# A change to a kernel

A Trainium2 kernel in Tile. Each change is traced through the code before it is run; then its result is given, and at the end why.

## The inputs

From the reference program:

~~~python
D_MODEL = 2048
BATCH = 1
SEQ = 256
DEPTH = 2
N_EVEN = (DEPTH + 1) // 2
N_ODD = DEPTH // 2
RMS_EPS = 1e-6
NEG_BIG = -1e30
MLSTM_WIDTH = D_MODEL // 2
MLSTM_HEADS = 4
MLSTM_DV = MLSTM_WIDTH // MLSTM_HEADS
MLSTM_DK = MLSTM_DV // 2
MLSTM_CHUNK = 64
F_BIAS_INIT = 3.0
RNN_WIDTH = D_MODEL // 2
RNN_BLOCKS = 8
RNN_BLOCK = RNN_WIDTH // RNN_BLOCKS
CONV_WIDTH = 4
CONV_LEFT = 2
RGLRU_C = 8.0
IN_SIZES = (MLSTM_HEADS * MLSTM_DK,
            MLSTM_HEADS * MLSTM_DK,
            MLSTM_WIDTH,
            MLSTM_WIDTH,
            4 * MLSTM_HEADS,
            RNN_WIDTH,
            RNN_WIDTH)
IN_SPLITS = tuple(sum(IN_SIZES[:i + 1]) for i in range(len(IN_SIZES) - 1))
D_IN = sum(IN_SIZES)
ATTN_HEADS = 16
ATTN_DH = D_MODEL // ATTN_HEADS
DILATED_PATTERNS = ((128, 1), (512, 4), (2048, 16))
ATTN_BLOCK = 64
ALIBI_MAX_BIAS = 8.0
D_FF = ((8 * D_MODEL + 3 * 256 - 1) // (3 * 256)) * 256
kernel_name = 'hybrid_mlstm_rglru_dilated_encoder'
def setup_inputs(seed: int = 0) -> dict:
    key = jax.random.key(seed)
    ks = jax.random.split(key, 24)
    f32 = jnp.float32
    nrm = lambda k, shape, scale: scale * jax.random.normal(k, shape, f32)
    gain = lambda k, shape: 1.0 + nrm(k, shape, 0.02)
    gate_offset = jnp.repeat(jnp.array([0.0, F_BIAS_INIT, 0.0, F_BIAS_INIT], f32), MLSTM_HEADS)
    u = jax.random.uniform(ks[10], (N_EVEN, 2, RNN_WIDTH), f32, minval=0.9, maxval=0.999)
    a0 = u ** (1.0 / RGLRU_C)
    lam = jnp.log(a0) - jnp.log1p(-a0)
    return {
        'x': nrm(ks[0], (BATCH, SEQ, D_MODEL), 1.0),
        'e_norm': gain(ks[1], (N_EVEN, D_MODEL)),
        'e_w_in': nrm(ks[2], (N_EVEN, D_MODEL, D_IN), D_MODEL ** -0.5),
        'e_gate_b': gate_offset + nrm(ks[3], (N_EVEN, 4 * MLSTM_HEADS), 0.5),
        'e_conv_w': nrm(ks[4], (N_EVEN, CONV_WIDTH, RNN_WIDTH), 0.5),
        'e_conv_b': nrm(ks[5], (N_EVEN, RNN_WIDTH), 0.02),
        'e_rg_wa': nrm(ks[6], (N_EVEN, 2, RNN_BLOCKS, RNN_BLOCK, RNN_BLOCK), RNN_BLOCK ** -0.5),
        'e_rg_ba': nrm(ks[7], (N_EVEN, 2, RNN_WIDTH), 0.02),
        'e_rg_wx': nrm(ks[8], (N_EVEN, 2, RNN_BLOCKS, RNN_BLOCK, RNN_BLOCK), RNN_BLOCK ** -0.5),
        'e_rg_bx': nrm(ks[9], (N_EVEN, 2, RNN_WIDTH), 0.02),
        'e_rg_lam': lam,
        'e_head_g': gain(ks[11], (N_EVEN, MLSTM_WIDTH)),
        'e_w_out': nrm(ks[12], (N_EVEN, D_MODEL, D_MODEL), D_MODEL ** -0.5),
        'o_norm': gain(ks[13], (N_ODD, D_MODEL)),
        'o_w_qkv': nrm(ks[14], (N_ODD, D_MODEL, 3 * D_MODEL), D_MODEL ** -0.5),
        'o_w_o': nrm(ks[15], (N_ODD, D_MODEL, D_MODEL), D_MODEL ** -0.5),
        'f_norm': gain(ks[16], (DEPTH, D_MODEL)),
        'f_w1': nrm(ks[17], (DEPTH, D_MODEL, D_FF), D_MODEL ** -0.5),
        'f_w3': nrm(ks[18], (DEPTH, D_MODEL, D_FF), D_MODEL ** -0.5),
        'f_w2': nrm(ks[19], (DEPTH, D_FF, D_MODEL), D_FF ** -0.5),
        'final_norm': gain(ks[20], (D_MODEL,)),
    }
def setup_inputs(seed=0):
    import zlib
    import numpy as np
    out = dict(_drawn_inputs(seed))
    spreads = {}
    factors = {'e_rg_ba': 8.0,
     'e_rg_bx': 8.0,
     'e_head_g': 6.744,
     'o_norm': 7.309,
     'f_norm': 3.014,
     'final_norm': 2.882}
    for name, (base, spread) in spreads.items():
        noise = np.random.default_rng([zlib.crc32(name.encode()), seed]).standard_normal(out[name].shape)
        drawn = base * np.exp(spread * noise) if base else spread * noise
        out[name] = __import__('jax').numpy.asarray(drawn.astype(out[name].dtype))
    for name, factor in factors.items():
        out[name] = (out[name] * factor).astype(out[name].dtype)
    return out
~~~

## The kernel

This version passes the check below.

~~~python
from contextlib import ExitStack
import numpy as np
import concourse.bass as bass
import concourse.tile as tile
from concourse import mybir
from concourse._compat import with_exitstack
F32 = mybir.dt.float32
F32R = mybir.dt.float32r
AF = mybir.ActivationFunctionType
ALU = mybir.AluOpType
PSUM = bass.MemoryType.PSUM
D = 2048
S = 256
P = 128
KB = D // P
CW = 512
NCD = D // CW
MH = 4
DK = 128
DV = 256
RB = 8
AH = 16
DH = 128
UPS = ((0, 6), (6, 11))
EPS = 1e-6
BIG = 1e30
G_E, G_F0, G_O, G_F1 = 0, 16, 32, 48
C_W, C_B = 64, 96
C_BA, C_BX, C_LAM, C_HG = 104, 120, 136, 152
C_N = 160
RAW_BUFS = 4
SPLIT_BUFS = 4
AHEAD = 3
SLOTS = 8
SLOT = 2112
EV_BUFS = 6
M4_BUFS = 6
CONC = 3
LAG = 1
WARM = 9
RS0 = 9
ORDER = "v0 x0 x1 q0 v1 q1 o0 o1 g0 g1"
class Chunk:
    def __init__(self, evac):
        self.acc = None
        self.at_once = getattr(evac, "at_once", False)
        self.evac = evac
@with_exitstack
def trunk_kernel(ctx: ExitStack, tc: tile.TileContext, a, out):
    nc = tc.nc
    V, A, PE, GP, SP = nc.vector, nc.scalar, nc.tensor, nc.gpsimd, nc.sync
    const = ctx.enter_context(tc.tile_pool(name="const", bufs=1))
    rawp = ctx.enter_context(tc.tile_pool(name="rawp", bufs=RAW_BUFS))
    whp = ctx.enter_context(tc.tile_pool(name="whp", bufs=SPLIT_BUFS))
    wlp = ctx.enter_context(tc.tile_pool(name="wlp", bufs=SPLIT_BUFS))
    evp = ctx.enter_context(tc.tile_pool(name="evp", bufs=EV_BUFS))
    s8p = ctx.enter_context(tc.tile_pool(name="s8p", bufs=SLOTS))
    m4p = ctx.enter_context(tc.tile_pool(name="m4p", bufs=M4_BUFS))
    rbp = ctx.enter_context(tc.tile_pool(name="rbp", bufs=2))
    smp = ctx.enter_context(tc.tile_pool(name="smp", bufs=6))
    accp = ctx.enter_context(tc.tile_pool(name="accp", bufs=4, space=PSUM))
    tpp = ctx.enter_context(tc.tile_pool(name="tpp", bufs=2, space=PSUM))
    mxp = ctx.enter_context(tc.tile_pool(name="mxp", bufs=2, space=PSUM))
    ctx.enter_context(tc.manual_schedule())
    def slot(shape, dt=F32, name="s8"):
        t = s8p.tile([P, SLOT], dt, tag="s8", name=name)
        n = int(np.prod(shape))
        v = t[:, :n]
        if len(shape) == 1:
            return v
        pat = {2: "p (a b) -> p a b", 3: "p (a b c) -> p a b c", 4: "p (a b c d) -> p a b c d"}[len(shape)]
        return v.rearrange(pat, **dict(zip("abcd"[1:], shape[1:])))
    def m4(shape, name="m4", dt=F32):
        t = m4p.tile([P, 1024], dt, tag="m4", name=name)
        n = int(np.prod(shape))
        return t[:, :n].rearrange("p (a b) -> p a b", b=shape[1])
    def ev(name="ev"):
        return evp.tile([P, CW], F32, tag="ev", name=name)
    def tp(name="tp"):
        return tpp.tile([P, 2, 256], F32, tag="tp", name=name)
    def mx(name="mx"):
        return mxp.tile([P, CW], F32, tag="mx", name=name)
    held = {"mx": False}
    def lag():
        for _ in range(LAG):
            yield
    def take():
        while held["mx"]:
            yield
        held["mx"] = True
    def give():
        held["mx"] = False
    def sm(n, name="sm"):
        t = smp.tile([P, 32], F32, tag="sm", name=name)
        return t[:, :n]
    def bcast(ap_dram, n):
        return bass.AP(tensor=ap_dram.tensor, offset=ap_dram.offset, ap=[[0, P], [1, n]])
    gbias = const.tile([P, 16], F32, name="gbias")
    half = const.tile([P, 16], F32, name="half")
    cpk = const.tile([P, 192], F32, name="cpk")[:, :C_N]
    cst = const.tile([P, 3, P], F32, name="cst")
    ehr = const.tile([MH, MH, P], F32R, name="ehr")
    ident, upper, lower = cst[:, 0, :], cst[:, 1, :], cst[:, 2, :]
    ones = const.tile([P, P], F32, name="ones")
    xT = const.tile([P, KB, 2, S], F32R, name="xT")
    hgh = const.tile([P, 16], F32, name="hgh")[:, :RB]
    def transpose(o, i, n=P):
        PE.transpose(o, i, ident[:n, :n])
    def power(dst, src, n):
        GP.tensor_tensor(dst, src, half[:, :n], op=ALU.pow)
    items = []
    steps = []
    x_in = {}
    def load_xT(k0, n):
        i, r = divmod(k0, 8)
        if i not in x_in:
            x_in[i] = slot((8, S), name="xin")
        SP.dma_start(x_in[i][:, r:r + n, :], a["xT"][:, k0:k0 + n, :])
    def use_xT(kb):
        src = x_in[kb // 8][:, kb % 8, :]
        g = cpk[:, G_E + kb:G_E + kb + 1]
        A.mul(xT[:, kb, 0, :], src, g)
        V.scalar_tensor_tensor(
            xT[:, kb, 1, :], src, g, xT[:, kb, 0, :].bitcast(F32), op0=ALU.mult, op1=ALU.subtract
        )
    def wload(src, n):
        def load(t):
            if n < 4:
                m = 2 if n else 1
                for k in range(0, 4, m):
                    load_xT(4 * n + k, m)
                    SP.dma_start(t[:, k:k + m, :], src[:, k:k + m, :])
                return
            SP.dma_start(t, src)
        return load
    loaded = {}
    pos = {"load": 0, "split": 0}
    def emit_load():
        i = pos["load"]
        if i < len(items):
            t = rawp.tile([P, 4, CW], F32, tag="raw", name="raw")
            items[i](t)
            loaded[i] = t
            pos["load"] += 1
    splits = {}
    def emit_split(s):
        st = steps[s]
        it = st["item"]
        raw = loaded[it][:, 2 * st["half"]:2 * st["half"] + 2, :]
        hi = whp.tile([P, 2, CW], F32R, tag="wh", name="wh")
        lo = wlp.tile([P, 2, CW], F32R, tag="wl", name="wl")
        for k in (0, 1) if s < 2 else (slice(0, 2),):
            if s < 2:
                use_xT(2 * s + k)
            elif s < KB // 2:
                use_xT(2 * s)
                use_xT(2 * s + 1)
            A.copy(hi[:, k], raw[:, k])
            V.tensor_tensor(lo[:, k], raw[:, k], hi[:, k].bitcast(F32), op=ALU.subtract)
        splits[s] = (hi, lo)
        if st["last_half"]:
            loaded.pop(it)
            emit_load()
    def add_unit(src, ch, kb0, first, last, act):
        items.append(wload(src, len(items)))
        it = len(items) - 1
        for h in range(2):
            steps.append({
                "item": it, "half": h, "last_half": h == 1, "ch": ch, "kb": kb0 + 2 * h, "act": act,
                "first": first and h == 0, "last": last and h == 1, "wide": False, "before": None,
            })
    def add_chunk(src, n_kg, act, evac, kgs=None):
        ch = Chunk(evac)
        for j, kg in enumerate(kgs or range(n_kg)):
            add_unit(src[kg], ch, 4 * kg, j == 0, j == n_kg - 1, act)
        return ch
    def add_blocks(units):
        for i in range(0, len(units), 2):
            pair = []
            for src, act, evac in units[i:i + 2]:
                items.append(wload(src, len(items)))
                pair.append((len(items) - 1, Chunk(evac), act))
            for h in range(2):
                for it, ch, act in pair:
                    steps.append({
                        "item": it, "half": h, "last_half": h == 1, "ch": ch, "kb": 8 * h, "act": act,
                        "first": h == 0, "last": h == 1, "wide": True, "before": None,
                    })
    urgent, queue, active = [], [], []
    def advance(lst):
        for g in list(lst):
            try:
                next(g)
            except StopIteration:
                lst.remove(g)
    def run_tasks():
        advance(urgent)
        while queue and len(active) < CONC:
            active.append(queue.pop(0))
        advance(active)
    flags = set()
    def until(flag):
        n = 0
        while flag not in flags:
            run_tasks()
            n += 1
            assert n < 10000, flag
    def narrow(st, hi, lo, toks):
        for j in range(2):
            x2 = st["act"](st["kb"] + j)
            f, e = st["first"] and j == 0, st["last"] and j == 1
            for t in toks:
                xh, xl = (x2[:, i, t * P:(t + 1) * P] for i in range(2))
                acc = st["ch"].acc[t]
                PE.matmul(acc, xh, hi[:, j, :], start=f, stop=False)
                PE.matmul(acc, xh, lo[:, j, :], start=False, stop=False)
                PE.matmul(acc, xl, hi[:, j, :], start=False, stop=e)
    def emit_step(s):
        st = steps[s]
        if st["before"]:
            st["before"]()
        for f in range(s, min(s + AHEAD + 1, len(steps))):
            if f not in splits and f >= pos["split"]:
                emit_split(f)
                pos["split"] = f + 1
        ch = st["ch"]
        hi, lo = splits.pop(s)
        if ch.acc is None:
            ch.acc = [accp.tile([P, CW], F32, tag="acc", name="acc") for _ in range(1 if st["wide"] else 2)]
        if st["wide"]:
            acc = ch.acc[0]
            wh, wl = (w.rearrange("p a (b f) -> p (a b) f", f=P) for w in (hi, lo))
            for j in range(8):
                x2 = st["act"](st["kb"] + j)
                f, e = st["first"] and j == 0, st["last"] and j == 7
                PE.matmul(acc, wh[:, j, :], x2.rearrange("p a b -> p (a b)"), start=f, stop=False)
                PE.matmul(acc[:, :S], wl[:, j, :], x2[:, 0, :], start=False, stop=e)
        else:
            narrow(st, hi, lo, (0, 1))
        run_tasks()
        if st["last"]:
            g = ch.evac(ch)
            if ch.at_once:
                next(g, None)
            urgent.append(g)
    def act_x(kb):
        return xT[:, kb]
    cur = {}
    def split2(dst, src):
        A.copy(dst[:, 0, :], src)
        V.tensor_tensor(dst[:, 1, :], src, dst[:, 0, :].bitcast(F32), op=ALU.subtract)
    def join(acc, dst):
        A.copy(dst, acc[:, S:])
        V.tensor_tensor(dst, acc[:, :S], dst, op=ALU.add)
    def rstd_rows(r):
        dg = ev("dg")
        for t in range(2):
            V.tensor_scalar(dg[:, t * P:(t + 1) * P], ident, r[:, t:t + 1], None, op0=ALU.mult)
        yield
        yield from lag()
        yield from take()
        ps = mx("rbp")
        for t in range(2):
            PE.matmul(ps[:, t * P:(t + 1) * P], ones, dg[:, t * P:(t + 1) * P], start=True, stop=True)
        yield
        rb = rbp.tile([P, S], F32, tag="rb", name="rb")
        V.tensor_copy(rb, ps[:, :S])
        give()
        cur["rB"] = rb
    def norm_evac(n, gains, ssq, xt, last=False):
        def gen(ch):
            c0 = (n % 2) * CW
            xs = [xt[n // 2][:, t, c0:c0 + CW] for t in range(2)]
            for t in range(2):
                V.tensor_tensor(xs[t], ch.acc[t], xs[t], op=ALU.add)
            for t in range(2):
                j = ev("sqj")
                A.activation(j, xs[t], AF.Square, accum_out=ssq[:, t, n:n + 1])
            ch.acc = None
            if last:
                yield
                for t in range(2):
                    V.tensor_tensor(xs[t], xs[t], cur["fg"][:, n * CW:(n + 1) * CW], op=ALU.mult)
                if n == NCD - 2:
                    cur["part"] = const.tile([P, 2], F32, name="ssq_part")
                    V.tensor_reduce(cur["part"], ssq[:, :, :NCD - 1], axis=mybir.AxisListType.X, op=ALU.add)
                    V.tensor_scalar(cur["part"], cur["part"], D * EPS, None, op0=ALU.add)
                return
            yield
            for p in range(2):
                if p and n < NCD - 1:
                    yield
                ps = tp("nT")
                for k in range(2):
                    f0 = (2 * p + k) * P
                    for t in range(2):
                        transpose(ps[:, k, t * P:(t + 1) * P], xs[t][:, f0:f0 + P])
                for k in range(2):
                    kb = 4 * n + 2 * p + k
                    g = cpk[:, gains + kb:gains + kb + 1]
                    A.mul(xT[:, kb, 0, :], ps[:, k, :], g)
                    V.scalar_tensor_tensor(
                        xT[:, kb, 1, :], ps[:, k, :], g, xT[:, kb, 0, :].bitcast(F32),
                        op0=ALU.mult, op1=ALU.subtract,
                    )
            flags.add(f"xT{gains}_{n}")
            if n == NCD - 1:
                r = const.tile([P, 2], F32, name=f"rstd{gains}")
                V.tensor_reduce(r, ssq, axis=mybir.AxisListType.X, op=ALU.add)
                V.tensor_scalar(r, r, 1.0 / D, EPS, op0=ALU.mult, op1=ALU.add)
                power(r, r, 2)
                cur["rstd"] = r
                if gains == G_O:
                    yield
                    yield from rstd_rows(r)
                flags.add(f"rstd{gains}")
        gen.at_once = n == NCD - 1
        return gen
    def act_norm(gains):
        def act(kb):
            until(f"xT{gains}_{kb // 4}")
            return act_x(kb)
        return act
    rg = {}
    def rg_block(b):
        def gen(ch):
            if b == 0:
                rg["xc"] = slot((RB, S), name="xc")
            xc = rg["xc"][:, b, :]
            e = ev("xr")
            xp = e[:, :260]
            V.memset(e[:, 0:2], 0.0)
            V.memset(e[:, 258:260], 0.0)
            while "rstd_e" not in flags:
                yield
            join(ch.acc[0], e[:, 2:258])
            ch.acc = None
            V.tensor_tensor(e[:, 2:258], e[:, 2:258], cur["rB"], op=ALU.mult)
            yield
            w = cpk[:, C_W + 4 * b:C_W + 4 * b + 4]
            A.activation(
                xc, xp[:, 2:258], AF.Identity, bias=cpk[:, C_B + b:C_B + b + 1], scale=w[:, 2:3],
            )
            for j in (0, 1, 3):
                V.scalar_tensor_tensor(xc, xp[:, j:j + S], w[:, j:j + 1], xc, op0=ALU.mult, op1=ALU.add)
            if b == RB - 1:
                queue.append(rg_scans())
            yield
        return gen
    def rg_scans():
        while "gates" not in flags:
            yield
        rg["h"] = slot((RB, S), name="rgh")
        wts = [rg_weights(0)]
        for c in range(RB // 2):
            if c + 1 < RB // 2:
                wts.append(rg_weights(c + 1))
            yield from rg_scan(c, wts.pop(0))
    def rg_weights(c):
        wt = m4((8, P), name="rgw")
        GP.dma_start(wt, a["rgw"][c])
        return wt.rearrange("p (k d b) f -> p k d b f", k=2, d=2)
    def rg_scan(c, wt):
        xc = rg["xc"][:, 2 * c:2 * c + 2, :]
        s1, s2 = slot((2, 2, 2, S), name="rg1"), slot((2, 2, 2, S), name="rg2")
        ta, tt = s1[:, 0], s1[:, 1]
        tx, te = s2[:, 0], s2[:, 1]
        for b in range(2):
            for d in range(2):
                q = 8 * d + 2 * c + b
                ps = tp("rgp").rearrange("p a b -> p (a b)")
                for k in range(2):
                    PE.matmul(ps[:, k * S:(k + 1) * S], wt[:, k, d, b, :], xc[:, b, :], start=True, stop=True)
                th = ev("tha")
                A.activation(th[:, :S], ps[:, :S], AF.Tanh, scale=0.5, bias=rg["hb"][:, q:q + 1])
                A.activation(tx[:, d, b, :], ps[:, S:], AF.Tanh, scale=0.5, bias=rg["hb"][:, 16 + q:17 + q])
                yield
                A.activation(ta[:, d, b, :], th[:, :S], AF.Exp, scale=rg["hc"][:, q:q + 1], bias=rg["hc"][:, q:q + 1])
                A.activation(tt[:, d, b, :], th[:, :S], AF.Tanh, scale=rg["nhc"][:, q:q + 1], bias=rg["nhc"][:, q:q + 1])
                V.scalar_tensor_tensor(tx[:, d, b, :], tx[:, d, b, :], 1.0, xc[:, b, :], op0=ALU.add, op1=ALU.mult)
        yield
        A.square(te, ta)
        V.scalar_tensor_tensor(tt, te, 1.0, tt, op0=ALU.add, op1=ALU.mult)
        yield
        A.activation(tt, tt, AF.Sqrt, scale=0.25)
        yield
        V.tensor_tensor(tx, tx, tt, op=ALU.mult)
        for b in range(2):
            V.tensor_tensor_scan(
                rg["h"][:, 2 * c + b, :], ta[:, 0, b, :], tx[:, 0, b, :], 0.0, op0=ALU.mult, op1=ALU.add
            )
        yield
        for b in range(2):
            V.tensor_tensor_scan(
                te[:, 1, b, ::-1], ta[:, 1, b, ::-1], tx[:, 1, b, ::-1], 0.0, op0=ALU.mult, op1=ALU.add
            )
        hs = rg["h"][:, 2 * c:2 * c + 2, :]
        V.tensor_tensor(hs, hs, te[:, 1], op=ALU.add)
        flags.add(f"rgh{c}")
        yield
    def gr_block(b):
        def gen(ch):
            if b % 4 == 0:
                rg["g"] = m4((4, S), "gr")
            t = rg["g"]
            g = t[:, b % 4, :]
            join(ch.acc[0], g)
            ch.acc = None
            V.tensor_tensor(g, g, cur["rB"], op=ALU.mult)
            yield
            if b % 4 < 3:
                return
            yield
            A.activation(t, t, AF.Gelu_apprx_tanh)
            yield
            b0 = b - 3
            while not {f"rgh{b0 // 2}", f"rgh{b0 // 2 + 1}"} <= flags:
                yield
            yt = ys["y", 8 + b0] = slot((4, 2, S), F32R, name="yb")
            V.tensor_tensor(t, t, rg["h"][:, b0:b0 + 4, :], op=ALU.mult)
            yield
            A.copy(yt[:, :, 0, :], t)
            yield
            V.tensor_tensor(yt[:, :, 1, :], t, yt[:, :, 0, :].bitcast(F32), op=ALU.subtract)
            for k in range(4):
                flags.add(f"y{8 + b0 + k}")
            yield
        return gen
    ml, ys = {}, {}
    def gates_task():
        rg["hb"] = const.tile([P, 32], F32, name="hb")
        V.tensor_scalar(rg["hb"], cpk[:, C_BA:C_BA + 32], 0.5, None, op0=ALU.mult)
        wg = cur.pop("wg")
        wgs = slot((KB, P), F32R, name="wgs")
        GP.memset(wgs.bitcast(F32), 0.0)
        while pos["split"] < 9:
            yield
        A.copy(wgs[:, :, :16], wg)
        V.tensor_tensor(wgs[:, :, 16:32], wg, wgs[:, :, :16].bitcast(F32), op=ALU.subtract)
        while pos["split"] < 12:
            yield
        yield from take()
        ps = mx("gp")
        for kb in range(KB):
            PE.matmul(ps, wgs[:, kb, :], act_x(kb).rearrange("p a b -> p (a b)"), start=kb == 0, stop=kb == KB - 1)
        yield
        e = ev("grow")
        grow = e[:32, :S]
        A.copy(e[:32, S:], ps[:32, S:])
        V.tensor_tensor(grow, ps[:32, :S], e[:32, S:], op=ALU.add)
        give()
        yield
        yield from lag()
        yield from take()
        gt = mx("gt")
        for t in range(2):
            transpose(gt[:, 32 * t:32 * t + 32], grow[:, t * P:(t + 1) * P], 32)
        yield
        gs = sm(32, "gs").rearrange("p (t j) -> p t j", t=2)
        gp = gt[:, :64].rearrange("p (t c j) -> p t c j", t=2, c=2)
        A.copy(gs, gp[:, :, 1, :])
        V.tensor_tensor(gs, gp[:, :, 0, :], gs, op=ALU.add)
        give()
        while "rstd_e" not in flags:
            yield
        g = const.tile([P, 2, 16], F32, name="gates")
        for t in range(2):
            V.scalar_tensor_tensor(g[:, t, :], gs[:, t, :], cur["rstd"][:, t:t + 1], gbias, op0=ALU.mult, op1=ALU.add)
        z = const.tile([P, 32], F32, name="lsz")
        V.tensor_copy(z[:, :16].rearrange("p (t j) -> p t j", t=2), g[:, :, 8:16])
        V.tensor_copy(z[:, 16:], cpk[:, C_LAM:C_LAM + 16])
        az = const.tile([P, 32], F32, name="lsa")
        V.scalar_tensor_tensor(az, z, -1.0, z, op0=ALU.mult, op1=ALU.max)
        A.activation(az, az, AF.Exp, scale=-1.0)
        A.activation(az, az, AF.Ln, bias=ones[:, 0:1])
        V.scalar_tensor_tensor(az, z, 0.0, az, op0=ALU.min, op1=ALU.subtract)
        rg["hc"] = const.tile([P, 16], F32, name="hc")
        rg["nhc"] = const.tile([P, 16], F32, name="nhc")
        V.tensor_scalar(rg["hc"], az[:, 16:], 4.0, None, op0=ALU.mult)
        V.tensor_scalar(rg["nhc"], az[:, 16:], -4.0, None, op0=ALU.mult)
        flags.add("gates")
        yield
        ls = az[:, :16].rearrange("p (t j) -> p t j", t=2)
        yield from lag()
        yield from take()
        fp = mx("fp")
        F = fp[:, :16].rearrange("p (t j) -> p t j", t=2)
        fw, bw = slice(0, 4), slice(4, 8)
        PE.matmul(F[:, 0, fw], upper, ls[:, 0, fw], start=True, stop=True)
        PE.matmul(F[:, 1, fw], ones, ls[:, 0, fw], start=True, stop=False)
        PE.matmul(F[:, 1, fw], upper, ls[:, 1, fw], start=False, stop=True)
        PE.matmul(F[:, 1, bw], lower, ls[:, 1, bw], start=True, stop=True)
        PE.matmul(F[:, 0, bw], ones, ls[:, 1, bw], start=True, stop=False)
        PE.matmul(F[:, 0, bw], lower, ls[:, 0, bw], start=False, stop=True)
        yield
        Fs = const.tile([P, 2, 8], F32, name="Fs")
        V.tensor_copy(Fs, F)
        give()
        nB = const.tile([P, 2, 8], F32, name="nB")
        V.tensor_tensor(nB, Fs, g[:, :, 0:8], op=ALU.subtract)
        ml["nB"] = nB
        yield
        yield from lag()
        yield from take()
        rp = mx("rp")
        for d in range(2):
            for t in range(2):
                transpose(rp[:4, d * S + t * P:d * S + (t + 1) * P], nB[:, t, 4 * d:4 * d + 4])
        yield
        rows = ev("nBrows")[:4, :].rearrange("p (d s) -> p d s", d=2)
        A.copy(rows, rp[:4, :].rearrange("p (d s) -> p d s", d=2))
        give()
        nM = ev("nMrows")[:4, :].rearrange("p (d s) -> p d s", d=2)
        nMs = m4((2, CW), "nMs", F32R)[:4]
        V.tensor_tensor_scan(nM[:, 0, :], rows[:, 0, :], rows[:, 0, :], BIG, op0=ALU.min, op1=ALU.min)
        V.tensor_tensor_scan(
            nM[:, 1, ::-1], rows[:, 1, ::-1], rows[:, 1, ::-1], BIG, op0=ALU.min, op1=ALU.min
        )
        nMf = nM.rearrange("p d s -> p (d s)")
        A.copy(nMs[:, 0, :], nMf)
        V.tensor_tensor(nMs[:, 1, :], nMf, nMs[:, 0, :].bitcast(F32), op=ALU.subtract)
        ml["nM"] = nMs
        yield
        yield from lag()
        yield from take()
        mp = mx("mp")
        for t in range(2):
            for d in range(2):
                o = 8 * t + 4 * d
                transpose(mp[:, o:o + 4], nM[:, d, t * P:(t + 1) * P], 4)
        yield
        em = const.tile([P, 2, 8], F32, name="em")
        V.tensor_tensor(em, mp[:, :16].rearrange("p (t j) -> p t j", t=2), Fs, op=ALU.subtract)
        give()
        A.activation(em, em, AF.Exp)
        ml["em"] = em
        flags.add("mprep")
        yield
    def qk_block(i, h):
        def gen(ch):
            if i == 0 and h == 0:
                ml["qk"] = slot((2, MH, S), name="qkT")
            while "rstd_e" not in flags:
                yield
            dst = ml["qk"][:, i, h, :]
            join(ch.acc[0], dst)
            ch.acc = None
            V.scalar_tensor_tensor(
                dst, dst, 1.0 if i else DK ** -0.5, cur["rB"], op0=ALU.mult, op1=ALU.mult
            )
            flags.add(f"qk{h}_{i}")
            if i == 1:
                queue.append(ml_head(h))
                if h % 2:
                    urgent.append(ml_out(h // 2))
            yield
        return gen
    def v_chunk(i):
        def gen(ch):
            if i == 0:
                ml["v"] = slot((2, MH, DV + 2), name="v")
                V.memset(ml["v"][:, :, :, DV:], 1.0)
            while "rstd_t" not in flags:
                yield
            for t in range(2):
                A.mul(
                    ml["v"][:, t, 2 * i:2 * i + 2, :DV],
                    ch.acc[t].rearrange("p (h e) -> p h e", h=2), cur["rstd"][:, t:t + 1],
                )
            ch.acc = None
            flags.add(f"v{i}")
            yield
        return gen
    def ml_head(h):
        yield
        yield from lag()
        while not {"mprep", f"qk{h}_0", f"qk{h}_1", f"v{h // 2}"} <= flags:
            yield
        qk, v, nB, nM, em = ml["qk"], ml["v"], ml["nB"], ml["nM"], ml["em"]
        yield from take()
        ps = mx("qkp")
        for s in range(2):
            PE.matmul(ps[:, s * S:(s + 1) * S], qk[:, 1, h, s * P:(s + 1) * P], qk[:, 0, h, :], start=True, stop=True)
        mb = mx("nMb").rearrange("p (d s) -> p d s", d=2)
        for i in range(2):
            PE.matmul(mb.rearrange("p d s -> p (d s)"), ehr[:, h, :], nM[:, i, :], start=i == 0, stop=i == 1)
        yield
        q6 = m4((6, P), "q6")
        w6 = m4((6, P), "w6")
        p4 = ps.rearrange("p (a b) -> p a b", b=P)
        for d, m in ((0, upper), (1, lower)):
            V.tensor_tensor(
                q6[:, 3 * d:3 * d + 3:2, :], p4[:, 0::3, :], m[:, None, :].to_broadcast([P, 2, P]), op=ALU.mult
            )
            A.copy(q6[:, 3 * d + 1, :], p4[:, 1 + d, :])
        w = w6.rearrange("p a b -> p (a b)")
        def args(o, n, d, t0, s):
            V.tensor_scalar(
                w[:, o:o + n], mb[:, d, t0:t0 + n], nB[:, s, 4 * d + h:4 * d + h + 1], 0.0,
                op0=ALU.subtract, op1=ALU.min,
            )
        args(0, 256, 0, 0, 0)
        args(256, 128, 0, 128, 1)
        args(384, 128, 1, 0, 0)
        args(512, 256, 1, 0, 1)
        give()
        yield
        A.activation(w, w, AF.Exp)
        yield
        V.tensor_tensor(w6, w6, q6, op=ALU.mult)
        yield
        yield from lag()
        yield from lag()
        if h == 0:
            ml["ss"] = const.tile([P, 2, MH], F32, name="mss")
            ml["h"] = slot((2, MH, DV), name="hacc")
        for d in range(2):
            for t in range(2):
                yield from take()
                num = mx("num")[:, :DV + 1]
                pairs = [(3 * d + 2 * t, t)]
                if t != d:
                    pairs.append((3 * d + 1, d))
                for j, (blk, s) in enumerate(pairs):
                    PE.matmul(num, w6[:, blk, :], v[:, s, h, :DV + 1], start=j == 0, stop=j == len(pairs) - 1)
                yield
                r = sm(2, "den")
                V.tensor_scalar(
                    r[:, 0:1], num[:, DV:], -1.0, em[:, t, 4 * d + h:4 * d + h + 1], op0=ALU.mult, op1=ALU.max
                )
                V.tensor_tensor(r[:, 1:2], r[:, 0:1], num[:, DV:], op=ALU.max)
                V.reciprocal(r[:, 1:2], r[:, 1:2])
                hd = ml["h"][:, t, h, :]
                if d == 0:
                    A.mul(hd, num[:, :DV], r[:, 1:2])
                else:
                    V.scalar_tensor_tensor(hd, num[:, :DV], r[:, 1:2], hd, op0=ALU.mult, op1=ALU.add)
                give()
                yield from lag()
        for t in range(2):
            j = ev("sqj")
            A.activation(j[:, :DV], ml["h"][:, t, h, :], AF.Square, accum_out=ml["ss"][:, t, h:h + 1])
        flags.add(f"mh{h}")
        yield
    def ml_out(c):
        while not {f"mh{2 * c}", f"mh{2 * c + 1}", f"go{c}"} <= flags:
            yield
        rs = sm(4, "mrs").rearrange("p (a b) -> p a b", a=2)
        V.tensor_scalar(rs, ml["ss"][:, :, 2 * c:2 * c + 2], 1.0 / DV, EPS, op0=ALU.mult, op1=ALU.add)
        rsf = rs.rearrange("p a b -> p (a b)")
        power(rsf, rsf, 4)
        yield
        yt = slot((4, 2, S), F32R, name="ya")
        ys["y", 4 * c] = yt
        es = []
        for t in range(2):
            y = ev("ya")
            for k in range(2):
                h = 2 * c + k
                V.scalar_tensor_tensor(
                    y[:, k * DV:(k + 1) * DV], ml["h"][:, t, h, :], rs[:, t, k:k + 1],
                    ml["go"][:, t, h * DV:(h + 1) * DV], op0=ALU.mult, op1=ALU.mult,
                )
            es.append(y)
        yield
        yield from lag()
        for p in range(2):
            ps = tp("yT")
            for k in range(2):
                for t in range(2):
                    f0 = (2 * p + k) * P
                    transpose(ps[:, k, t * P:(t + 1) * P], es[t][:, f0:f0 + P])
            for k in range(2):
                kb = 2 * p + k
                g = hgh[:, 4 * c + kb:4 * c + kb + 1]
                A.mul(yt[:, kb, 0, :], ps[:, k, :], g)
                V.scalar_tensor_tensor(
                    yt[:, kb, 1, :], ps[:, k, :], g, yt[:, kb, 0, :].bitcast(F32), op0=ALU.mult, op1=ALU.subtract
                )
                flags.add(f"y{4 * c + 2 * p + k}")
            yield
    def o_chunk(c):
        def gen(ch):
            if c == 0:
                ml["go"] = slot((2, 1024), name="go")
                ml["ro"] = const.tile([P, 2], F32, name="ro")
                V.tensor_scalar(ml["ro"], cur["rstd"], 0.5, None, op0=ALU.mult)
            go = ml["go"][:, :, c * CW:(c + 1) * CW]
            for t in range(2):
                A.activation(go[:, t, :], ch.acc[t], AF.Tanh, scale=ml["ro"][:, t:t + 1])
            ch.acc = None
            yield
            V.tensor_scalar(go, go, 1.0, None, op0=ALU.add)
            flags.add(f"go{c}")
            yield
        return gen
    def act_y(kb):
        until(f"y{kb}")
        return ys["y", kb // 4 * 4][:, kb % 4]
    xt = []
    def load_x():
        for i in range(2):
            t = slot((2, 1024), name="xres")
            GP.dma_start(t, a["x"][:, :, i * 1024:(i + 1) * 1024])
            xt.append(t)
    at = {}
    def att_qk(i, h):
        def gen(ch):
            e = ev("aqk")
            t = e[:, :S]
            while f"rstd{G_O}" not in flags:
                yield
            if i == 0:
                ab = ev("abias")
                GP.dma_start(ab[:, :384], a["abias"][:, h, :])
                at["bias", h] = ab
                at["qk", h] = m4((4, S), "aqk", F32R)
            join(ch.acc[0], t)
            ch.acc = None
            V.scalar_tensor_tensor(t, t, 1.0 if i else -(DH ** -0.5), cur["rB"], op0=ALU.mult, op1=ALU.mult)
            split2(at["qk", h][:, 2 * i:2 * i + 2, :], t)
            if i == 1:
                queue.append(att_head(h))
            yield
        return gen
    def att_v(g):
        def gen(ch):
            t_v = slot((2, 2, CW), F32R, "av")
            while f"rstd{G_O}" not in flags:
                yield
            for t in range(2):
                r = cur["rstd"][:, t:t + 1]
                A.mul(t_v[:, 0, t, :], ch.acc[t], r)
                V.scalar_tensor_tensor(
                    t_v[:, 1, t, :], ch.acc[t], r, t_v[:, 0, t, :].bitcast(F32), op0=ALU.mult, op1=ALU.subtract
                )
            ch.acc = None
            at["v", g] = t_v
            yield
        return gen
    def mm3(o, lhs, rhs, start, stop):
        PE.matmul(o, lhs[0], rhs[0], start=start, stop=False)
        PE.matmul(o, lhs[0], rhs[1], start=False, stop=False)
        PE.matmul(o, lhs[1], rhs[0], start=False, stop=stop)
    def att_head(h):
        qk, v, ab = at.pop(("qk", h)), at["v", h // 4], at.pop(("bias", h))
        if h % 4 == 0:
            at["o", h // 4] = slot((4, 2, S), F32R, name="oT")
        yield
        yield from lag()
        yield from take()
        ps = mx("asc")
        for t in range(2):
            tk = slice(t * P, (t + 1) * P)
            mm3(ps[:, t * S:(t + 1) * S], (qk[:, 0, tk], qk[:, 1, tk]), (qk[:, 2, :], qk[:, 3, :]), True, True)
        yield
        sn = ev("asn")
        st = sm(6, "ast")
        for t in range(2):
            V.tensor_tensor_reduce(
                sn[:, t * S:(t + 1) * S], ps[:, t * S:(t + 1) * S], ab[:, P - t * P:P - t * P + S],
                1.0, 3e38, op0=ALU.add, op1=ALU.min, accum_out=st[:, t:t + 1],
            )
            A.activation(
                sn[:, t * S:(t + 1) * S], sn[:, t * S:(t + 1) * S], AF.Exp, scale=-1.0, bias=st[:, t:t + 1],
                accum_out=st[:, 2 + t:3 + t],
            )
        give()
        V.reciprocal(st[:, 4:6], st[:, 2:4])
        for t in range(2):
            V.tensor_scalar(
                sn[:, t * S:(t + 1) * S], sn[:, t * S:(t + 1) * S], st[:, 4 + t:5 + t], None, op0=ALU.mult
            )
        yield
        yield from lag()
        pt = tp("apT")
        for k in range(2):
            for t in range(2):
                transpose(pt[:, k, t * P:(t + 1) * P], sn[:, t * S + k * P:t * S + (k + 1) * P])
        pv = m4((2, CW), "apv", F32R)
        split2(pv, pt.rearrange("p a b -> p (a b)"))
        yield
        yield from lag()
        yield from take()
        po = mx("apo")
        hs = slice(h % 4 * DH, h % 4 * DH + DH)
        for k in range(2):
            ks = slice(k * S, (k + 1) * S)
            mm3(po[:, :S], (v[:, 0, k, hs], v[:, 1, k, hs]), (pv[:, 0, ks], pv[:, 1, ks]), k == 0, k == 1)
        yield
        split2(at["o", h // 4][:, h % 4], po[:, :S])
        give()
        flags.add(f"ao{h}")
        yield
    def act_o(kb):
        until(f"ao{kb}")
        return at["o", kb // 4][:, kb % 4]
    def ffn(l, gains, nxt):
        st = {}
        act = act_norm(gains)
        def up1(c):
            def gen(ch):
                while f"rstd{gains}" not in flags:
                    yield
                es = []
                for t in range(2):
                    e = ev("up")
                    A.activation(e, ch.acc[t], AF.Silu, scale=cur["rstd"][:, t:t + 1])
                    es.append(e)
                ch.acc = None
                st["e", c] = es
                flags.add(f"up{l}_{c}")
                yield
            return gen
        def up3(c):
            def gen(ch):
                while f"up{l}_{c}" not in flags:
                    yield
                es = st.pop(("e", c))
                for t in range(2):
                    V.scalar_tensor_tensor(
                        es[t], ch.acc[t], cur["rstd"][:, t:t + 1], es[t], op0=ALU.mult, op1=ALU.mult
                    )
                ch.acc = None
                yield
                yield from lag()
                h = st["h", c] = slot((4, 2, S), F32R, name="hT")
                for p in range(2):
                    ps = tp("hTp")
                    for k in range(2):
                        f0 = (2 * p + k) * P
                        for t in range(2):
                            transpose(ps[:, k, t * P:(t + 1) * P], es[t][:, f0:f0 + P])
                    A.copy(h[:, 2 * p:2 * p + 2, 0, :], ps)
                    V.tensor_tensor(
                        h[:, 2 * p:2 * p + 2, 1, :], ps, h[:, 2 * p:2 * p + 2, 0, :].bitcast(F32), op=ALU.subtract
                    )
                    for k in range(2):
                        flags.add(f"h{l}_{4 * c + 2 * p + k}")
                    yield
            return gen
        def act_h(kb):
            until(f"h{l}_{kb}")
            return st["h", kb // 4][:, kb % 4]
        for hidx, (c0, c1) in enumerate(UPS):
            for c in range(c0, c1):
                add_chunk(a["w1"][l, c], 4, act, up1(c))
                add_chunk(a["w3"][l, c], 4, act, up3(c))
            if hidx == 1:
                ssq = const.tile([P, 2, NCD], F32, name=f"ssq{l}")
            for n in range(NCD):
                if hidx == 0:
                    def evac(ch, n=n):
                        c_ = (n % 2) * CW
                        for t in range(2):
                            dst = xt[n // 2][:, t, c_:c_ + CW]
                            V.tensor_tensor(dst, ch.acc[t], dst, op=ALU.add)
                        ch.acc = None
                        yield
                else:
                    evac = norm_evac(n, nxt, ssq, xt, last=nxt < 0)
                add_chunk(a["w2"][l, n], c1 - c0, act_h, evac, kgs=range(c0, c1))
        return ssq
    V.memset(ones, 1.0)
    A.dma_start(cpk, a["cpk"])
    A.copy(half[:, :2], ones[:, :2])
    GP.memset(half, -0.5)
    warm = mx("warm")
    for _ in range(WARM):
        PE.matmul(warm[:, :P], ones, ones, start=True, stop=True)
    def more_consts():
        while pos["split"] < 24:
            yield
        V.tensor_scalar(hgh, cpk[:, C_HG:C_HG + RB], 0.5, None, op0=ALU.mult)
        A.copy(ehr.rearrange("p a b -> p (a b)"), cur.pop("ehot"))
    def first_rstd():
        sums = ev("xss")[:, :S]
        while pos["split"] < RS0:
            yield
        for i in range(2):
            x = x_in.pop(i)
            A.square(x, x)
            yield
            for h in (4, 2):
                V.tensor_tensor(x[:, :h, :], x[:, :h, :], x[:, h:2 * h, :], op=ALU.add)
            if i == 0:
                V.tensor_tensor(sums, x[:, 0, :], x[:, 1, :], op=ALU.add)
            else:
                for h in range(2):
                    V.tensor_tensor(sums, sums, x[:, h, :], op=ALU.add)
        yield
        yield from lag()
        yield from take()
        ps = mx("xss")
        for t in range(2):
            PE.matmul(ps[:, t:t + 1], sums[:, t * P:(t + 1) * P], ones[:, 0:1], start=True, stop=True)
        yield
        r = const.tile([P, 2], F32, name="rstd_e")
        V.tensor_scalar(r, ps[:, :2], 1.0 / D, EPS, op0=ALU.mult, op1=ALU.add)
        give()
        power(r, r, 2)
        cur["rstd"] = r
        flags.add("rstd_t")
        yield
        yield from rstd_rows(r)
        flags.add("rstd_e")
    def part(p):
        n = int(p[-1]) if p[-1].isdigit() else 0
        if p[0] == "v":
            add_chunk(a["w_v"][n], 4, act_x, v_chunk(n))
        elif p[0] == "o":
            add_chunk(a["w_og"][n], 4, act_x, o_chunk(n))
        elif p[0] == "x":
            add_blocks([(a["w_xr"][b], act_x, rg_block(b)) for b in range(4 * n, 4 * n + 4)])
        elif p[0] == "q":
            add_blocks([(a["w_qk"][4 * i + h], act_x, qk_block(i, h)) for h in (2 * n, 2 * n + 1) for i in range(2)])
        elif p[0] == "g":
            add_blocks([(a["w_gr"][b], act_x, gr_block(b)) for b in range(4 * n, 4 * n + 4)])
    for p in ORDER.split():
        part(p)
    def out_proj(w, gains, act, name, order):
        ssq = const.tile([P, 2, NCD], F32, name=name)
        chs = [Chunk(norm_evac(n, gains, ssq, xt)) for n in range(NCD)]
        flat = [kg for kgs in order for kg in kgs]
        for kgs in order:
            for n in range(2):
                for kg in kgs:
                    add_unit(w[n, kg], chs[n], 4 * kg, kg == flat[0], kg == flat[-1], act)
        for n in range(2, NCD):
            for kg in range(4):
                add_unit(w[n, kg], chs[n], 4 * kg, kg == 0, kg == 3, act)
    first = len(steps)
    out_proj(a["w_out"], G_F0, act_y, "ssq_o0", ((0, 2), (3,), (1,)))
    steps[first + 8]["before"] = load_x
    ffn(0, G_F0, G_O)
    act = act_norm(G_O)
    for g in range(4):
        add_chunk(a["w_av"][g], 4, act, att_v(g))
        add_blocks([(a["w_aqk"][16 * i + 4 * g + h], act, att_qk(i, 4 * g + h)) for h in range(4) for i in range(2)])
    out_proj(a["w_o"], G_F1, act_o, "ssq_o1", ((0, 1, 2), (3,)))
    ssq = ffn(1, G_F1, -1)
    def load_fg():
        cur["fg"] = slot((D,), name="fg")
        GP.dma_start(cur["fg"], bcast(a["final_norm"], D))
    steps[-90]["before"] = load_fg
    for _ in range(RAW_BUFS):
        emit_load()
    wg = cur["wg"] = m4((KB, 16), "wg")
    SP.dma_start(wg, a["wg"])
    SP.dma_start(cst, a["cst"])
    SP.dma_start(gbias, bcast(a["gate_b"], 16))
    ehot = cur["ehot"] = ev("ehot")[:MH, :]
    SP.dma_start(ehot, a["ehot"].rearrange("p a b -> p (a b)"))
    urgent.append(more_consts())
    urgent.append(first_rstd())
    queue.append(gates_task())
    tail = AHEAD + 1
    for s in range(len(steps) - tail):
        emit_step(s)
    while urgent or active or queue:
        run_tasks()
    for s in range(pos["split"], len(steps)):
        emit_split(s)
    n = NCD - 1
    ch = steps[-1]["ch"]
    ends = [splits.pop(s) for s in range(len(steps) - tail, len(steps))]
    r = const.tile([P, 2], F32, name="rstd_f")
    for t in range(2):
        for st, (hi, lo) in zip(steps[-tail:], ends):
            narrow(st, hi, lo, (t,))
        xs = xt[n // 2][:, t, CW:]
        V.tensor_tensor(xs, ch.acc[t], xs, op=ALU.add)
        A.activation(ev("sqj"), xs, AF.Square, accum_out=ssq[:, t, n:n + 1])
        o = ev("out")
        V.tensor_tensor(o, xs, cur["fg"][:, n * CW:], op=ALU.mult)
        rt = r[:, t:t + 1]
        V.tensor_scalar(rt, ssq[:, t, n:n + 1], cur["part"][:, t:t + 1], 1.0 / D, op0=ALU.add, op1=ALU.mult)
        power(rt, rt, 1)
        rows = slice(t * P, (t + 1) * P)
        V.tensor_scalar(xt[0][:, t, :], xt[0][:, t, :], rt, None, op0=ALU.mult)
        SP.dma_start(out[rows, :2 * CW], xt[0][:, t, :])
        A.mul(xt[1][:, t, :CW], xt[1][:, t, :CW], rt)
        A.dma_start(out[rows, 2 * CW:3 * CW], xt[1][:, t, :CW])
        V.tensor_scalar(o, o, rt, None, op0=ALU.mult)
        SP.dma_start(out[rows, 3 * CW:], o)
def tiled(w):
    k, n = w.shape
    return np.ascontiguousarray(w.reshape(k // 512, 4, P, n // CW, CW).transpose(3, 0, 2, 1, 4))
def blocks(w):
    n = w.shape[1]
    return np.ascontiguousarray(w.reshape(KB, P, n // P, P).transpose(2, 1, 0, 3)).reshape(n // P, P, 4, CW)
def per_partition(v):
    return v.reshape(-1, P).T
def constants():
    i = np.arange(P)
    cst = np.stack([i[:, None] == i, i[:, None] <= i, i[:, None] >= i], 1).astype(np.float32)
    ehot = np.zeros((MH, MH, P), np.float32)
    for h in range(MH):
        ehot[h, h] = 1.0
    d = np.abs(i[:, None] + P - np.arange(384))
    n = (d <= 64).astype(int) + (d % 4 == 0) + (d % 16 == 0)
    slopes = np.exp2(np.float32(-8.0) * np.arange(1, AH + 1, dtype=np.float32) / np.float32(AH))
    pen = slopes[:, None, None] * d.astype(np.float32)
    ab = np.where(n > 0, pen - np.log(np.maximum(n, 1)).astype(np.float32), np.float32(BIG))
    return cst, ehot, np.ascontiguousarray(ab.transpose(1, 0, 2).astype(np.float32))
def arrange(x, e_norm, e_w_in, e_gate_b, e_conv_w, e_conv_b, e_rg_wa, e_rg_ba, e_rg_wx, e_rg_bx,
            e_rg_lam, e_head_g, e_w_out, o_norm, o_w_qkv, o_w_o, f_norm, f_w1, f_w3, f_w2, final_norm):
    c = np.ascontiguousarray
    w = e_w_in[0]
    q, k, v, o, g, xr, gr = np.split(w, np.cumsum([512, 512, 1024, 1024, 16, 1024])[:6], axis=1)
    perm = np.r_[0:4, 8:12, 4:8, 12:16]
    cst, ehot, ab = constants()
    cpk = np.concatenate(
        [per_partition(e_norm[0]), per_partition(f_norm[0]), per_partition(o_norm[0]), per_partition(f_norm[1]),
         e_conv_w[0].reshape(4, RB, P).transpose(2, 1, 0).reshape(P, 32), per_partition(e_conv_b[0]),
         per_partition(e_rg_ba[0].reshape(-1)), per_partition(e_rg_bx[0].reshape(-1)),
         per_partition(e_rg_lam[0].reshape(-1)), per_partition(e_head_g[0])], axis=1)
    rgw = np.stack([e_rg_wa[0], e_rg_wx[0]]).reshape(2, 2, RB // 2, 2, P, P)
    return {
        "xT": c(x[0].T.reshape(KB, P, S).transpose(1, 0, 2)),
        "x": c(x[0].reshape(2, P, D).transpose(1, 0, 2)),
        "w_v": tiled(v), "w_xr": blocks(xr), "w_qk": blocks(np.concatenate([q, k], axis=1)),
        "w_og": tiled(o), "w_gr": blocks(gr),
        "wg": c(g[:, perm].reshape(KB, P, 16).transpose(1, 0, 2)),
        "gate_b": c(e_gate_b[0][perm]),
        "cpk": c(cpk), "cst": cst, "ehot": ehot, "abias": ab,
        "rgw": c(rgw.transpose(2, 4, 0, 1, 3, 5)).reshape(RB // 2, P, 8, P),
        "w_out": tiled(e_w_out[0]),
        "w_av": tiled(o_w_qkv[0][:, 2 * D:]), "w_aqk": blocks(o_w_qkv[0][:, :2 * D]),
        "w_o": tiled(o_w_o[0]),
        "w1": np.stack([tiled(f_w1[l]) for l in range(2)]),
        "w3": np.stack([tiled(f_w3[l]) for l in range(2)]),
        "w2": np.stack([tiled(f_w2[l]) for l in range(2)]),
        "final_norm": c(final_norm),
    }
def kernel(**inputs):
    import concourse.bacc as _bacc
    from concourse.bass_utils import run_bass_kernel_spmd as _run
    arrays = arrange(**{k: np.asarray(v) for k, v in inputs.items()})
    nc = _bacc.Bacc("TRN2", target_bir_lowering=False, num_devices=1)
    maps, aps = {}, {}
    for name, v in arrays.items():
        maps[f"in_{name}"] = v
        aps[name] = nc.dram_tensor(f"in_{name}", v.shape, mybir.dt.from_np(v.dtype), kind="ExternalInput").ap()
    out = nc.dram_tensor("out_0", (S, D), F32, kind="ExternalOutput").ap()
    with tile.TileContext(nc) as tc:
        trunk_kernel(tc, aps, out)
    r = _run(nc, [maps], core_ids=[0])
    return r.results[0]["out_0"].reshape(1, S, D)
~~~

## The check

Each version is built for the chip and then run in the instruction-level simulator with its race detector on. The run must end, and the outputs must be finite and agree with the reference within bounds. A version can fail by a data race, a semaphore race, a deadlock, NaN or inf, wrong values, a read of memory that it has not written, or a refusal by the build. The simulator fills memory that was never written with NaN and refuses most reads of bytes that still belong to an earlier tile. Tile gives a tile its slot at its first write; tiles of one tag take their slots in the order in which the code first writes them, while other ready work may be reordered; a deadlock over slots is found when the kernel is built.

## Change 1, to the kernel above

~~~diff
--- before.py
+++ after.py
@@ -80,16 +80,18 @@
         return tpp.tile([P, 2, 256], F32, tag="tp", name=name)
     def mx(name="mx"):
         return mxp.tile([P, CW], F32, tag="mx", name=name)
-    held = {"mx": False}
+    held = {"mx": False, "free": 0}
+    clock = {"step": 0}
     def lag():
         for _ in range(LAG):
             yield
     def take():
-        while held["mx"]:
+        while held["mx"] or clock["step"] < held["free"]:
             yield
         held["mx"] = True
     def give():
         held["mx"] = False
+        held["free"] = clock["step"] + 2
     def sm(n, name="sm"):
         t = smp.tile([P, 32], F32, tag="sm", name=name)
         return t[:, :n]
@@ -194,6 +196,7 @@
             except StopIteration:
                 lst.remove(g)
     def run_tasks():
+        clock["step"] += 1
         advance(urgent)
         while queue and len(active) < CONC:
             active.append(queue.pop(0))
~~~

### Trace

1. Hunks. (a) `held` gains `"free": 0`, and `clock = {"step": 0}` is new. `take()` now also waits while `clock["step"] < held["free"]`, and `give()` sets free to step + 2. This touches admission to tag `mx` (2 PSUM slots). (b) `run_tasks` adds 1 to the clock before advancing the tasks. No operand, shape or index changes. Emission order changes, and with it the lifetimes in tags `acc`, `ev`, `m4` and `s8`.

2. Does the gate terminate? `until` and the final drain both call `run_tasks`, so the clock grows on every spin. No `take()` runs before the first `run_tasks`. Free is finite, so no Python loop is endless. This closes.

3. Clock in the first phase. `act_x` never calls `until`, so the `run_tasks` of step s runs at clock s+1. `emit_step(s)` leaves `pos["split"] = s+4`. Order v0 x0 x1 puts v0 at steps 0-7, blocks b0/b1 at 8-11, b2/b3 at 12-15 and b4/b5 at 16-19.

4. `first_rstd` passes `RS0 = 9` at step 5, squares at 5 and 6, sums at 7 and lags at 8. `gates_task` passes split 12 at step 8 and takes `gp`. At step 9 it gives at clock 10, so free = 12. The old code let `first_rstd` take at step 10. Now it takes at step 11, gives at step 12 (clock 13, free = 15) and sets `rstd_t` at 12 instead of 11.

5. Consequence for `acc`, `bufs=4`: v0 holds two, and b0 and b1 hold one each. b2 first writes at step 12, before that step's `run_tasks` emits v0's `A.mul`. Does it lock? The `xss` matmul was emitted at step 11, ahead of b2 on PE. The remaining chain is V, GP and A, and split 15 on A and V reuses the slot released by step 11. The `A.mul` can therefore run while PE waits. The old margin is lost, but this place closes.

6. Next, `rstd_rows`. Old: dg at 12, lag at 13, take at 14 and `rstd_e` at 15. New: dg at 13, lag at 14. At step 14 the clock is 15 = free, and `gates_task` takes `gt`. It gives at step 15 (clock 16, free = 18). `first_rstd` takes at step 17 and sets `rstd_e` at step 18.

7. `acc` again. v0 is released by code of step 12. b0, b1, b2 and b3 hold all four slots, because each waits at `while "rstd_e" not in flags: yield` before `join(ch.acc[0], ...)`. Old `rstd_e` at 15 let the joins be emitted before step 16. Now step 16 emits b4's first matmul, a fifth live `acc`, while the joins come at step 18.

8. Can the joins overtake? They read only `acc` and write `e`, so their data is ready. In emission order, step 17 first emits `emit_split(20)`. Its `A.copy(hi...)` needs a `wh` slot. With `SPLIT_BUFS = 4` that is split 16's slot, last read by step 16's matmuls, which are blocked. The joins' `A.copy` follows it on ScalarE, and the V half follows the corresponding `lo` write. PE also holds the `rbp` matmul of step 17 behind b4. The Trainium skill's PSUM page describes the ScalarE and VectorE queues as strict FIFO, and its TensorE page keeps matmuls in program order. In emission order the cycle is: b4 matmul → b0 join → A.copy of split 20 → step 16 matmul, which is b4's own.

9. What could break the cycle? Only a builder that issues the ready join ahead of split 20. The kernel enters `tc.manual_schedule()`, whose body is not printed. Its name suggests that the written order is kept, but this is not certain.

10. `ev`, 6 slots. At step 16: ehot, e0, e1, dg, e2, e3 = 6. The sums tile ended at 11 and grow at 14. e4 is written at step 19, after e0..e3 have finished in that urgent pass. This closes.

11. Later phases. Attention heads arrive 4 steps apart and each has two takes at about 3 steps. By hand, head 3 of a group ends near step 25 after head 0's start, against a 24-step group, so the backlog stays at about two heads. `ev` stays within 6. The mLSTM heads need 20 takes, about 60 steps, and the excess is spun in `until("y4")`. At step 88 `s8` holds v, hacc, go, the first ya, one yb and two xres, which is 7, and the second ya makes 8. This closes narrowly.

12. Weighing. There is no race or wrong value, because Tile orders accesses and the arithmetic is unchanged. The fault met first is the slot cycle on `acc` at step 16, closed through `wh`, provided the written order holds per engine. The forecast is a deadlock found by the build. The remaining chance of a pass lies in reordering around split 20.

Verdict before the run: it deadlocks (chance of passing: 22 in 100).

### Result

The version deadlocked.

~~~text
DeadlockException: Deadlock detected!
Tile acc_582 (needed by I-583, InstMatmult from kernel.py::239) is waiting for a slot of tag 'acc' (without tag= or offset=, a tile's tag is its name) of pool 'accp' (bufs=4); all of that tag's slots are held by acc_361, acc_401, acc_476, acc_505.
Tile wh_602 (needed by I-604, InstTensorCopy from kernel.py::160) is waiting for a slot of tag 'wh' (without tag= or offset=, a tile's tag is its name) of pool 'whp' (bufs=4); all of that tag's slots are held by wh_501, wh_525, wh_548, wh_576.
Tile raw_679 (needed by I-680, InstDMACopy from kernel.py::136) is waiting for a slot of tag 'raw' (without tag= or offset=, a tile's tag is its name) of pool 'rawp' (bufs=4); all of that tag's slots are held by raw_445, raw_474, raw_552, raw_580.
If the tiles on a line above must be live at the same time, raise bufs= for their tag or give some of them another tag.
  line 1049, in kernel: with tile.TileContext(nc) as tc:
~~~

## Trying a fix

Steps 6 to 8 found it: acc_582 is b4's fifth `acc`, wh_602 split 20's, both from kernel lines 239 and 160; raw_679 queues behind. The two-step cooldown sets `rstd_e` at 18. The repair must restore step 15 while keeping the gate: one step does.

~~~diff
--- before.py
+++ after.py
@@ -92,5 +92,5 @@
     def give():
         held["mx"] = False
-        held["free"] = clock["step"] + 2
+        held["free"] = clock["step"] + 1
     def sm(n, name="sm"):
         t = smp.tile([P, 32], F32, tag="sm", name=name)
~~~

With one step, `gp` gives at 9, `xss` takes at 10 and gives at 11, `gt` runs at 12 and 13, `rbp` takes at 14, so `rstd_e` is set at 15 and b0 and b1 join before step 16. Same-pass retakes stay barred. The new risk is mLSTM heads starving each other; by hand they end near step 75, before `until("y0")` at step 80 and `load_x` at 88. A pass is likely. Chance of passing: 86 in 100.

The patched version passed the check.

The run confirms that a one-step cooldown, which by recount sets `rstd_e` at step 15, removes the slot cycle; it does not show the exact steps, and it was not made on a chip. The patch cures the fault at its source. A take still waits for a later `run_tasks` pass than the give; the second pass of spacing is given up. That the repair "must restore step 15" is too strict: by the same recount, `rstd_e` at step 16 would still have the joins written ahead of split 20, so they could run while b4 waits; that was not run. That the heads end near step 75 remains an estimate.

## Why change 1 failed

The rule is the message's own: a tile waits while all `bufs=4` slots of its tag are held. Here the reads that free a slot were written behind a copy that waits for the blocked matmul. Before the change `rstd_e` was set at step 15, so the joins of b0 and b1 were written before step 16 needed a fifth `acc`; that order protected these lines.

On a chip. The build stops while the instructions are being ordered, so no program exists and nothing reaches a chip.

The trace in hindsight. Steps 6 to 8 decided it, and the recount agrees with them.

One slip: step 4 says "sums at 7"; the sum for `i == 0` is written at step 6 and only that for the second half at 7. It changes nothing later. Another slip: step 11 counts one `yb` at step 88, but `gr_block(7)`, whose last step is 79, has written the second by then, so the tiles that step 11 lists would be nine, not eight.

Step 9 rested on the unprinted body of `manual_schedule()`; the message settles that the joins did not overtake. Step 11's "near step 25" and "about 60 steps" are estimates, and its slot counts under the two-step gate were never run: the failing version stopped earlier, and the patched version has a shorter gate.

To carry over. When a change delays who may take a shared tag, recount at which step each flag that releases another tag is set, and compare it with the step that first needs one slot more than `bufs`. Then check whether the releasing reads are written behind any instruction of the same engine that waits for the blocked one.
